# A change to a kernel

A Trainium2 kernel in raw Bass. Each change is traced through the code before it is run; then its result is given, and at the end why.

## The inputs

From the reference program:

~~~python
D_MODEL = 1024
BATCH = 1
SEQ = 1024
DEPTH = 1
GRID_W = 64
CTX_LEN = 256
N_MOD = 6
EPS = 1e-6
RW_HEAD_DIM = 64
RW_HEADS = (D_MODEL // 2) // RW_HEAD_DIM
RW_WIDTH = RW_HEADS * RW_HEAD_DIM
RW_DECAY_LORA = 64
RW_AAA_LORA = 64
RW_GATE_LORA = 128
RW_GN_EPS = 1e-5 * RW_HEAD_DIM
CONV_K = 3
HG_KEY_DIM = 64
HG_VAL_DIM = 64
HG_HEADS = (D_MODEL // 2) // HG_VAL_DIM
HG_KWIDTH = HG_HEADS * HG_KEY_DIM
HG_VWIDTH = HG_HEADS * HG_VAL_DIM
HG_CHUNK = 32
D_MIX = RW_WIDTH + HG_VWIDTH
IN_SPLITS = (RW_WIDTH, RW_WIDTH, RW_WIDTH, 2 * RW_DECAY_LORA, 2 * RW_AAA_LORA, RW_GATE_LORA,
             HG_KWIDTH, HG_KWIDTH, HG_KWIDTH, HG_VWIDTH, HG_VWIDTH)
P_IN = sum(IN_SPLITS)
N_EXPERTS = 64
N_GROUPS = 8
TOPK_GROUPS = 4
TOP_K = 8
D_EXPERT = D_MODEL // 4
D_SHARED = D_MODEL // 4
ROUTE_SCALE = 2.5
MOE_BLOCK = 256
CONV_WIDTH = 4
MIX_WIDTH = 2 * D_MODEL
ATT_HEAD_DIM = 64
ATT_WIDTH = MIX_WIDTH // 4
ATT_HEADS = ATT_WIDTH // ATT_HEAD_DIM
Q_BLOCK = 128
SSD_HEAD_DIM = 64
def setup_inputs(seed=0):
    out = dict(first_inputs(seed))
    for name, value in second_inputs(seed + 1).items():
        if name != "x":
            out[name + "_2"] = value
    return out
def setup_inputs(seed=0):
    import zlib
    import numpy as np
    out = dict(_drawn_inputs(seed))
    spreads = {}
    factors = {'rw_lnx_g': 2.978,
     'rw_lnx_b': 5.606,
     'hg_norm_g': 2.914,
     'q_norm_g_2': 8.0,
     'k_norm_g_2': 8.0,
     'ssd_conv_b_2': 3.518,
     'lru_b_a_2': 63.082,
     'lru_b_x_2': 29.348}
    for name, (base, spread) in spreads.items():
        noise = np.random.default_rng([zlib.crc32(name.encode()), seed]).standard_normal(out[name].shape)
        drawn = base * np.exp(spread * noise) if base else spread * noise
        out[name] = jnp.asarray(drawn.astype(out[name].dtype))
    for name, factor in factors.items():
        out[name] = (out[name] * factor).astype(out[name].dtype)
    return out
~~~

## The kernel

This version passes the check below. Parts that the changes do not touch are left out, as marked.

~~~python
from contextlib import ExitStack
import concourse.bass as bass
from concourse import mybir
import numpy as np
F32 = mybir.dt.float32
F32R = mybir.dt.float32r
BF16 = mybir.dt.bfloat16
I32 = mybir.dt.int32
U32 = mybir.dt.uint32
ALU = mybir.AluOpType
ACT = mybir.ActivationFunctionType
AX = mybir.AxisListType
P = 128
BANK = 512
D = 1024
KD = D // P
SEQ = 1024
CTX = 256
TOK = CTX + SEQ
GRID_W = 64
GRID_H = SEQ // GRID_W
# ... lines 22 to 32 left out
LAT_TILES = SEQ // P
# ... lines 34 to 40 left out
N_EXPERTS = 64
# ... lines 42 to 51 left out
SSD_CHUNKS = SEQ // P
# ... lines 53 to 73 left out
class Stage:
# ... lines 75 to 82 left out
    def sb(self, name, shape, dt=F32):
        return self.ctx.enter_context(self.nc.sbuf_tensor(f"{self.name}_{name}", shape, dt))
    def psum(self, name, shape):
        return self.ctx.enter_context(self.nc.psum_tensor(f"{self.name}_{name}", shape, F32))
# ... lines 87 to 98 left out
def constant_tiles(nc, ctx):
    def sb(name, shape):
        return ctx.enter_context(nc.sbuf_tensor(name, shape, F32))
# ... lines 102 to 110 left out
def make_constants(nc, pool, c):
    def keep(ap, pattern, base, mult, op=ALU.is_ge):
# ... lines 113 to 214 left out
def project_first(nc, consts, x, cx, mods, norm_g, w, par, rw, hg):
# ... lines 216 to 229 left out
    C = float(np.exp(-0.5))
    RC, HC = HALF // RW_CHUNK, HALF // HG_CHUNK
    sources = [[(cx[0:P], 1), (cx[P:2 * P], 1), (x[0:P], 0), (x[P:2 * P], 0), (x[2 * P:3 * P], 0), (x[3 * P:3 * P + 64], 0)],
               [(x[320 + j * P:min(320 + (j + 1) * P, SEQ)], 0) for j in range(6)]]
    NT = 6
    with Stage(nc, "front") as st:
# ... lines 236 to 301 left out
        def latent(n):
            return (slice(CTX, HALF), slice(0, HALF - CTX)) if n < QT else (slice(0, HALF), slice(HALF - CTX, SEQ))
# ... lines 304 to 327 left out
        def _(sp):
# ... lines 329 to 333 left out
            def rows_x(half, j):
                src, idx = sources[half][j]
# ... lines 336 to 339 left out
            def norm_rows(half):
                rows = [(gain, norm_g.rearrange("(o e) -> o e", o=1))]
                for idx in ((0, 1) if half == 0 else (0,)):
                    rows += [(row_scale[idx], mods[idx:idx + 1, D:2 * D]), (row_shift[idx], mods[idx:idx + 1, 0:D])]
# ... lines 344 to 431 left out
        def _(pe):
            def turn(half):
# ... lines 434 to 436 left out
                for j, (src, idx) in enumerate(sources[half]):
# ... lines 438 to 521 left out
        def _(act):
# ... lines 523 to 525 left out
            def norm(half):
                for j in range(NT + 1):
                    t = half * NT + j
                    if j < NT:
                        src, idx = sources[half][j]
# ... lines 531 to 660 left out
        def _(dve):
            def norm(half):
                dve.wait_ge(rows_loaded, 16 * (5 if half == 0 else 8))
                for idx in ((0, 1) if half == 0 else (0,)):
                    op = nc.vector.scalar_tensor_tensor(row_scale[idx], row_scale[idx], 1.0, gain, ALU.add, ALU.mult)
                dve.drain()
                for j in range(NT + 1):
                    t = half * NT + j
                    if j < NT:
                        src, idx = sources[half][j]
# ... lines 671 to 677 left out
                        nc.vector.scalar_tensor_tensor(yb[0:size, t % 2], xb[0:size, t % 2], part[:, 2:3], row_scale[idx][0:size],
                                                       ALU.mult, ALU.mult).then_inc(scaled, 1)
                        dve.drain()
                        nc.vector.tensor_tensor(yb[0:size, t % 2], yb[0:size, t % 2], row_shift[idx][0:size], ALU.add).then_inc(y_made, 1)
# ... lines 682 to 844 left out
def rwkv_mix(nc, consts, rw, par, mix):
# ... lines 846 to 850 left out
    A, R, B, K, V = 0, 1, 2, 0, 1
    with Stage(nc, "rwmix") as st:
# ... lines 853 to 861 left out
        S, faded = each("S", [P, 2, 2, 2, HEAD]), each("faded", [P, 2, 2, HEAD])
        y2, sq = (each(n, [P, 2, 2, HEAD]) for n in ("y2", "sq"))
        yacc = each("yacc", [P, LAT_TILES // 2, 2 * P])
        yn, res = each("yn", [P, 2, P]), each("res", [P, 2 * P])
# ... lines 866 to 883 left out
        def slots(n):
# ... lines 885 to 921 left out
        order = [(n, p) for n in range(TILES + 1) for p in slots(n)]
# ... lines 923 to 1003 left out
        def _(pe):
            def body(n, p, u, b):
# ... lines 1006 to 1102 left out
                elif p == "back":
# ... lines 1104 to 1107 left out
                    for e in range(2):
                        op = nc.tensor.transpose(b[:, 0, span(TT_AT + e * P, P)], yn[u][:, e, :], consts["ident"][:, :])
# ... lines 1110 to 1162 left out
        def _(dve):
# ... lines 1164 to 1166 left out
            def body(n, p, u, b):
# ... lines 1168 to 1230 left out
                elif p == "norm":
# ... lines 1232 to 1234 left out
                    nc.vector.tensor_tensor(yn[u][:].rearrange("p e (h v) -> p h e v", h=2), y2[u][:],
# ... lines 1236 to 1284 left out
def hgrn_mix(nc, consts, hg, par, mix):
# ... lines 1286 to 1304 left out
    with Stage(nc, "hgmix") as st:
# ... lines 1306 to 1308 left out
        g = st.sb("g", [P, QT, SEQ])
# ... lines 1310 to 1313 left out
        yacc = st.sb("yacc", [P, QT, SEQ])
# ... lines 1315 to 1631 left out
def output_route(nc, consts, mix, w, resid, mods, norm_g, router_w, router_b, yn, sh_w, tb, table, total):
    GE = N_EXPERTS // N_GROUPS
# ... lines 1634 to 1636 left out
    with Stage(nc, "out1") as st:
# ... lines 1638 to 1641 left out
        x, y = st.sb("x", [P, 3, D]), tb["xg"][:, :, 0:D]
        gained, gain, scale, shift = (rows[:, j, :] for j in range(4))
        ms = st.sb("ms", [P, 2, 4])
        rw = st.sb("rw", [P, KD, N_EXPERTS])
        rb = st.sb("rb", [P, N_EXPERTS])
        score = st.sb("score", [P, 2, N_EXPERTS])
        sel, left = st.sb("sel", [P, N_EXPERTS]), st.sb("left", [P, N_EXPERTS])
# ... lines 1649 to 1651 left out
        before, base = st.sb("before", [P, P]), st.sb("base", [P, N_EXPERTS])
        chosen, sofar = st.sb("chosen", [P, 3, N_EXPERTS]), st.sb("sofar", [P, 3, N_EXPERTS])
        gates = st.sb("gates", [P, NT, N_EXPERTS])
        pick, place = st.sb("pick", [P, N_EXPERTS]), st.sb("place", [P, 2, TOP_K])
# ... lines 1656 to 1672 left out
        def _(sp):
# ... lines 1674 to 1682 left out
            def gates_of(t):
                sp.wait_ge(gates_made, t + 1)
                sp.dma_start(yn[t * P:(t + 1) * P, D:], gates[:, t, :]).then_inc(gates_stored, 16)
# ... lines 1686 to 1699 left out
            sp.dma_start(rb[:, :], router_b.rearrange("(o e) -> o e", o=1).broadcast_to([P, N_EXPERTS])).then_inc(router_loaded, 16)
# ... lines 1701 to 1705 left out
            for i in range(NT):
                sp.wait_ge(x1_made, i + 1)
                sp.dma_start(total[PART + i * P:PART + (i + 1) * P, :], x[:, i % 3, :]).then_inc(x_stored[i % 3], 16)
# ... lines 1709 to 1715 left out
                sp.dma_start(yn[i * P:(i + 1) * P, 0:D], y[:, i % 2, :]).then_inc(y_stored[i % 2], 16)
                if i + 3 < NT:
                    residual(i + 3)
                for j in range(2, SPOTS):
                    sp.dma_start(total[j * PART + i * P:j * PART + (i + 1) * P, :], none[:, :]).then_inc(none_sent, 16)
# ... lines 1721 to 1729 left out
            sp.wait_ge(none_sent, 16 * (SPOTS - 2) * NT)
        @block.gpsimd
        def _(pool):
            nc.gpsimd.iota(empty[:].rearrange("p (a l) -> p a l", l=QUARTER), [[0, P // QUARTER], [1, QUARTER]], base=SEQ,
                           channel_multiplier=0, allow_small_or_imprecise_dtypes=True)
            nc.gpsimd.memset(none[:, :], 0.0)
            nc.gpsimd.iota(base[:, :], [[SEQ, N_EXPERTS]], base=1, channel_multiplier=0, allow_small_or_imprecise_dtypes=True)
# ... lines 1737 to 1742 left out
        def _(pe):
            def rank(t):
# ... lines 1745 to 1747 left out
                op = nc.tensor.matmul(pr[:, 0:N_EXPERTS], before[:, :], chosen[:, t % 3, :], start=True, stop=(t == 0))
                if t >= 1:
                    op = nc.tensor.matmul(pr[:, 0:N_EXPERTS], consts["ones"][:, :], sofar[:, t % 3, :], start=False, stop=True)
# ... lines 1751 to 1772 left out
            def logit(t):
# ... lines 1774 to 1778 left out
                for k in range(KD):
                    op = nc.tensor.matmul(pl[:, 0:N_EXPERTS], h2[:, k, t * P:(t + 1) * P], rw[:, k, :],
# ... lines 1781 to 1808 left out
        def _(act):
# ... lines 1810 to 1826 left out
            def sigmoid(t):
# ... lines 1828 to 1830 left out
                nc.scalar.activation(score[:, t % 2, :], pl[:, 0:N_EXPERTS], ACT.Sigmoid).then_inc(scored, 1)
# ... lines 1832 to 1850 left out
        def _(dve):
# ... lines 1852 to 1867 left out
            def choose(t):
# ... lines 1869 to 1904 left out
                nc.vector.reduce_sum(tot[:, 0:1], left[:, :], axis=AX.X)
# ... lines 1906 to 1909 left out
            def places(t):
                dve.wait_ge(counted, t + 1)
                nc.vector.tensor_tensor(pick[:, :], pr[:, 0:N_EXPERTS], base[:, :], ALU.add).then_inc(ranked, 1)
# ... lines 1913 to 1939 left out
                if i == 4:
                    dve.wait_ge(iotas, 1)
                if i >= 3:
                    choose(i - 3)
                if i >= 4:
                    places(i - 4)
                if i < NT - 1:
                    norm(i)
            for t in range(NT - 3, NT):
                choose(t)
                places(t - 1)
            places(NT - 1)
SPOTS = 4
QUARTER = P // SPOTS
QUADS = (SEQ * TOP_K + (QUARTER - 1) * N_EXPERTS + N_EXPERTS - TOP_K) // QUARTER // SPOTS + 1
PART = SEQ + QUARTER
OWNERS = QUADS + 4
PLACES = 5 * P * P
PLACED = 6
IN_FLIGHT = 8
EXPERTS_AHEAD = 4
DOWN_AHEAD = 7
def place_tokens(nc, pool, tb, table, t):
    pool.wait_ge(tb["placed"], t + 1)
    for r in range(TOP_K):
        n = t * TOP_K + r
        if n >= IN_FLIGHT:
            pool.wait_ge(tb["sent"][n % IN_FLIGHT], 16 * (n // IN_FLIGHT))
        nc.gpsimd.indirect_dma_start(table, bass.IndirectOffsetOnAxis(ap=tb["to"][:, n:n + 1], axis=0), tb["tok"][:, t:t + 1], None)\
            .then_inc(tb["sent"][n % IN_FLIGHT], 16)
def shared_expert(nc, consts, total, wdn, exp_w, gain, yn, tb, table):
    MT = D_EXPERT // P
    NE = N_EXPERTS
    QUARTER_BITS = QUARTER.bit_length() - 1
    SPOT_BITS = SPOTS.bit_length() - 1
    with Stage(nc, "shared") as st:
        wgu, h2, pgu = tb["sh_wgu"], tb["h2"], tb["ps"]
        wd = st.sb("wd", [P, MT, D])
        sg = st.sb("sg", [P, 2, BANK])
        hid = st.sb("hid", [P, MT, SEQ])
        cnt = st.sb("cnt", [P, 2, NE])
        cnt_i = st.sb("cnt_i", [P, 2, NE], I32)
        nb, end, start, one = (st.sb(n, [P, NE]) for n in ("nb", "end", "start", "one"))
        cmp = st.sb("cmp", [P, SPOTS, NE])
        lane, behind = st.sb("lane", [P, SPOTS]), st.sb("behind", [P, 1])
        own = st.sb("own", [P, 5, SPOTS])
        row = st.sb("row", [P, SPOTS], U32)
        places = st.sb("places", [P, P])
        y = st.sb("y", [P, LAT_TILES, D])
        gain_row = st.sb("gain_row", [P, D])
        pd = st.psum("pd", [P, 4, BANK])
        loaded, gu_ready, sg_ready, hid_ready, y_ready, y_used = (
            st.sem(n) for n in ("loaded", "gu_ready", "sg_ready", "hid_ready", "y_ready", "y_used"))
        iotas, counted, row_made, own_made, turned, places_turned = (
            st.sem(n) for n in ("iotas", "counted", "row_made", "own_made", "turned", "places_turned"))
        fetched, FETCHED = tb["sent"][0], 16 * (LAT_TILES * TOP_K // IN_FLIGHT + SPOTS)
        y_stored, gain_loaded = st.sem("y_stored"), st.sem("gain_loaded")
        st.sems.extend(tb["sent"] + [tb["placed"], tb["sh_loaded"]])
        block = st.block()
        parts = [(m, h) for h in range(SEQ // BANK) for m in range(MT)]
        BEGUN = MT
        DOWN = LAT_TILES * (D // BANK)
        own_row, place_rows = pgu[0:1, 0, 0, :], pgu[:, 0, 1, 0:P]
        @block.sync
        def _(sp):
            def expert(e):
                if e:
                    sp.sem_inc(tb["loaded"][e], 16)
                for j in range(2):
                    sp.dma_start(tb["exp_wgu"][:, e, :, j, :], exp_w[j][e].rearrange("(k p) m -> p k m", p=P)).then_inc(tb["loaded"][e], 16)
            sp.dma_start(wd[:], wdn.rearrange("(k p) m -> p k m", p=P)).then_inc(loaded, 16)
            sp.dma_start(gain_row[:, :], gain.broadcast_to([P, D])).then_inc(gain_loaded, 16)
            expert(0)
            sp.wait_ge(gu_ready, len(parts))
            for e in range(1, tb["exp_wgu"].shape[1]):
                expert(e)
            for t in range(LAT_TILES):
                sp.wait_ge(y_used, 2 * (t + 1))
                sp.dma_start(total[t * P:(t + 1) * P, :], y[:, t, :]).then_inc(y_stored, 16)
            sp.wait_ge(y_stored, 16 * LAT_TILES)
# ... lines 2020 to 2025 stand in the diff
                pool.wait_ge(tb["sent"][u], 16 * (LAT_TILES * TOP_K // IN_FLIGHT))
            pool.wait_ge(row_made, 1)
            for j in range(SPOTS):
                nc.gpsimd.indirect_dma_start(places[:, j * QUARTER:(j + 1) * QUARTER], None, table.rearrange("(b l) c -> b (l c)", l=QUARTER),
# ... lines 2030 to 2036 stand in the diff
            nc.tensor.matmul(pd[:, 1, 0:NE], consts["ones"][:, :], tb["counts"][:, :], start=True, stop=True).then_inc(counted, 1)
            for c in range(BEGUN):
                pe.sem_inc(gu_ready, 1)
            for c in range(BEGUN, len(parts)):
                m, h = parts[c]
                pe.wait_ge(hid_ready, c - 1)
                for j in range(2):
                    for k in range(KD):
                        op = nc.tensor.matmul(pgu[:, c % 2, j, :], wgu[:, j, k, m * P:(m + 1) * P],
                                              h2[:, k, h * BANK:(h + 1) * BANK], start=(k == 0), stop=(k == KD - 1))
                op.then_inc(gu_ready, 1)
            pe.wait_ge(loaded, 16)
            pe.wait_ge(hid_ready, len(parts))
            pe.wait_ge(own_made, 1)
            for j in range(SPOTS):
                op = nc.tensor.transpose(own_row[:, j * P:(j + 1) * P], own[:, 0, j:j + 1], consts["ident"][:, :])
            op.then_inc(turned, 1)
            for c in range(DOWN):
                t, h = c // 2, c % 2
                if c >= 4:
                    pe.wait_ge(y_used, c - 3)
                for k in range(MT):
                    op = nc.tensor.matmul(pd[:, c % 4, :], hid[:, k, t * P:(t + 1) * P],
                                          wd[:, k, h * BANK:(h + 1) * BANK], start=(k == 0), stop=(k == MT - 1))
                op.then_inc(y_ready, 1)
                if c == DOWN // 4:
                    pe.wait_ge(fetched, FETCHED)
                    nc.tensor.transpose(place_rows, places[:, :], consts["ident"][:, :]).then_inc(places_turned, 1)
        @block.scalar
        def _(act):
            for c in range(len(parts)):
                act.wait_ge(gu_ready, c + 1)
                if c >= 2:
                    act.wait_ge(hid_ready, c - 1)
                nc.scalar.activation(sg[:, c % 2, :], pgu[:, c % 2, 0, :], ACT.Silu).then_inc(sg_ready, 1)
        @block.vector
        def _(dve):
            def hidden(c):
                m, h = parts[c]
                dve.wait_ge(sg_ready, c + 1)
                nc.vector.tensor_tensor(hid[:, m, h * BANK:(h + 1) * BANK], sg[:, c % 2, :], pgu[:, c % 2, 1, :],
                                        ALU.mult).then_inc(hid_ready, 1)
            nc.vector.memset(one[:, :], 1.0)
            for j in range(SPOTS):
                nc.vector.memset(behind[j * QUARTER:(j + 1) * QUARTER, :], float(j * PART))
            for c in range(BEGUN):
                hidden(c)
            dve.wait_ge(counted, 1)
            nc.vector.tensor_scalar(cnt[:, 0, :], pd[:, 1, 0:NE], float(QUARTER - 1), None, ALU.add)
            dve.drain()
            nc.vector.tensor_copy(cnt_i[:, 0, :], cnt[:, 0, :])
            dve.drain()
            nc.vector.tensor_scalar(cnt_i[:, 1, :], cnt_i[:, 0, :], QUARTER_BITS, None, ALU.logical_shift_right)
            dve.drain()
            nc.vector.tensor_copy(cnt[:, 1, :], cnt_i[:, 1, :])
            dve.drain()
            nc.vector.tensor_scalar(nb[:, :], cnt[:, 1, :], 1.0, None, ALU.max)
            dve.drain()
            nc.vector.tensor_tensor_scan(end[:, :], one[:, :], nb[:, :], 0.0, ALU.mult, ALU.add)
            dve.drain()
            nc.vector.tensor_tensor(start[:, :], end[:, :], nb[:, :], ALU.subtract)
            dve.wait_ge(iotas, 1)
            nc.vector.tensor_tensor(cmp[:], over(end[:, :], SPOTS), last_of(lane[:, :], NE), ALU.is_le)
            dve.drain()
            nc.vector.tensor_scalar(cnt[:, 0, :], start[:, :], -1.0, 0.0, ALU.add, ALU.max)
            nc.vector.reduce_sum(own[:, 1, :], cmp[:], axis=AX.X)
            dve.drain()
            nc.vector.tensor_copy(cnt_i[:, 0, :], cnt[:, 0, :])
            nc.vector.tensor_scalar(own[:, 0, :], own[:, 1, :], float(NE - 1), None, ALU.min).then_inc(own_made, 1)
            nc.vector.tensor_tensor(cmp[:], cmp[:], over(nb[:, :], SPOTS), ALU.mult)
            dve.drain()
            nc.vector.tensor_scalar(tb["done"][0:1, :], cnt_i[0:1, 0, :], SPOT_BITS, None, ALU.logical_shift_right)
            nc.vector.reduce_sum(own[:, 2, :], cmp[:], axis=AX.X)
            nc.vector.scalar_tensor_tensor(own[:, 3, :], own[:, 1, :], float(SEQ // QUARTER), lane[:, :], ALU.mult, ALU.add)
            dve.drain()
            nc.vector.tensor_tensor(own[:, 4, :], own[:, 3, :], own[:, 2, :], ALU.subtract)
            dve.drain()
            nc.vector.tensor_copy(row[:, :], own[:, 4, :]).then_inc(row_made, 1)
            for c in range(BEGUN, len(parts)):
                hidden(c)
            dve.wait_ge(turned, 1)
            nc.vector.tensor_copy(tb["owner"][0:1, :].rearrange("o (j b) -> o j b", j=SPOTS),
                                          own_row.rearrange("o (j b) -> o j b", j=SPOTS)[:, :, 0:OWNERS])
            dve.wait_ge(gain_loaded, 16)
            for c in range(DOWN):
                t, at = c // 2, slice(c % 2 * BANK, (c % 2 + 1) * BANK)
# ... lines 2123 to 2130 stand in the diff
                dve.wait_ge(y_ready, c + 1)
                nc.vector.tensor_tensor(y[:, t, at], pd[:, c % 4, :], gain_row[:, at], ALU.mult).then_inc(y_used, 1)
def routed_experts(nc, consts, yn, tb, routed, gain, total):
    NB = QUADS
    MT = D_EXPERT // P
    WS = EXPERTS_AHEAD
    WD = DOWN_AHEAD
    BS = 4
    CH = 4
    KC = KD // CH
    STEP = CH + MT
    R = 4
    assert MT == 2 and STEP * BS % R == 0
    with Stage(nc, "routed") as st:
        wgu = tb["exp_rows"]
        wd = st.sb("wd", [P, WD, MT, D])
        fixed = st.sb("fixed", [P, R, SPOTS - 1, D])
        gate = st.sb("gate", [P, BS])
        idx = tb["idx"]
        yidx = [st.sb(f"yidx{u}", [P, 1], U32) for u in range(2)]
        xg = tb["xg"]
        x = st.sb("x", [P, 2, KD, P])
        hid = consts["hg_from"][:].rearrange("p d t -> p (d t)")
        hT = st.sb("hT", [P, MT, P])
        gain_row = st.sb("gain_row", [P, D])
        y = consts["rw_mask"][:].rearrange("p (u m) e t -> p u (m e t)", u=2)
        p_x = st.psum("p_x", [P, 2, BANK])
        p_gu = st.psum("p_gu", [P, BANK])
        p_h = st.psum("p_h", [P, BANK])
        p_y = st.psum("p_y", [P, 2, BANK])
        loaded = tb["loaded"]
        st.sems.extend(loaded)
        second_loaded = [st.sem(f"second_loaded{w}") for w in range(WD)]
        gathered, idx_made = tb["gathered"], tb["idx_made"]
        st.sems.extend(gathered + [idx_made])
        scattered = tb["scattered"]
        st.sems.extend(scattered)
        (x_turned, x_made, first_copied, others_copied, chunk_done, sg_made, hid_made, h_turned, hT_made, gate_made, yidx_made, y_made) = (
            st.sem(n) for n in ("x_turned", "x_made", "first_copied", "others_copied", "chunk_done", "sg_made", "hid_made", "h_turned",
                                "hT_made", "gate_made", "yidx_made", "y_made"))
        gain_loaded = st.sem("gain_loaded")
        gather_turn, scatter_turn = st.sem("gather_turn"), st.sem("scatter_turn")
        block = st.block()
        def turns(body):
            for j in range(NB):
                body(j, j % BS, j // BS)
        def begins(j):
            return isinstance(j, int) and j == 0
        def ends(j):
            return isinstance(j, int) and j == NB - 1
        def owner(eng, j, spot):
            return eng.value_load(tb["owner"][0:1, bass.ds(j + spot * OWNERS, 1)], min_val=0, max_val=N_EXPERTS - 1)
        def uses(r, b):
            return r * (BS // 2) + (b // 2 + 1)
        def up_step(j, c):
            return j * STEP + c
        def down_step(j, m):
            return NB * STEP + m if ends(j) else j * STEP + (STEP + CH + m)
        def place_of(b, c):
            return (b * STEP + c) % R
        def spot(s):
            return slice(s * P // SPOTS, (s + 1) * P // SPOTS)
        @block.sync
        def _(sp):
            def first(e, w):
                for j in range(2):
                    sp.dma_start(tb["exp_wgu"][:, w, :, j, :], routed[j][bass.ds(e, 1)].rearrange("o (k p) m -> p (o k) m", p=P))\
                        .then_inc(loaded[w], 16)
            def second(e, w):
                sp.dma_start(wd[:, w], routed[2][bass.ds(e, 1)].rearrange("o (k p) m -> p (o k) m", p=P)).then_inc(second_loaded[w], 16)
            def next_first(e, before, w):
                quad = sp.value_load(tb["done"][0:1, bass.ds(before + 1, 1)], min_val=0, max_val=NB - 2)
                sp.wait_ge(chunk_done, quad * STEP + CH)
                first(e, w)
            def next_second(e, before, w):
                quad = sp.value_load(tb["done"][0:1, bass.ds(before + 1, 1)], min_val=0, max_val=NB - 2)
                sp.wait_ge(chunk_done, quad * STEP + 2 * STEP)
                second(e, w)
            sp.dma_start(gain_row[:, :], gain.broadcast_to([P, D])).then_inc(gain_loaded, 16)
            for w in range(1, WD):
                sp.sem_inc(second_loaded[w], 16)
            for w in range(WS):
                second(w, w)
            for e in range(WS, N_EXPERTS):
                next_first(e, e - WS, e % WS)
                if e < WD:
                    second(e, e)
                else:
                    next_second(e, e - WD, e % WD)
        @block.gpsimd
        def _(pool):
            def gather(j, b, r):
                pool.wait_ge(idx_made, j + 1)
                if not isinstance(j, int) or j >= 2:
# ... lines 2225 to 2231 stand in the diff
                pool.wait_ge(yidx_made, j + 1)
                if not isinstance(j, int) or j >= 1:
# ... lines 2234 to 2240 stand in the diff
                    gather(j + 3, (b + 3) % BS, r + (b + 3) // BS)
                if not begins(j):
                    scatter(j - 1, (b - 1) % BS, r + (b - 1) // BS)
            turns(body)
            scatter(NB - 1, BS - 1, NB // BS - 1)
            for u in range(2):
                pool.wait_ge(scattered[u], 16 * (NB // 2))
                pool.wait_ge(gathered[u], 16 * (NB // 2))
        @block.tensor
        def _(pe):
            def turn(j, b, r):
                pe.wait_ge(gathered[b % 2], 16 * uses(r, b))
                if not begins(j):
                    pe.wait_ge(x_made, j)
                for k in range(KD):
                    op = nc.tensor.transpose(p_x[:, k // 4, (k % 4) * P:(k % 4 + 1) * P], xg[:, b % 2, k * P:(k + 1) * P],
                                             consts["ident"][:, :])
                op.then_inc(x_turned, 1)
            def copies(g):
                pe.wait_ge(first_copied, g + 1)
                pe.wait_ge(others_copied, g + 1)
            def up(j, b):
                e = owner(pe, j, 0)
                pe.wait_ge(x_made, j + 1)
                if not begins(j):
                    pe.wait_ge(hid_made, j)
                for c in range(CH):
                    copies(up_step(j, c))
                    for k in range(c * KC, (c + 1) * KC):
                        cols = slice((k - c * KC) * BANK, (k - c * KC + 1) * BANK)
                        for s in range(SPOTS):
                            w = wgu[:, bass.ds(e % WS, 1), k * BANK:(k + 1) * BANK] if s == 0 else fixed[:, place_of(b, c), s - 1, cols]
                            op = nc.tensor.matmul(p_gu[spot(s), :], x[:, b % 2, k, spot(s)], w, start=(k == 0), stop=(k == KD - 1))
                    op.then_inc(chunk_done, 3 if begins(j) and c == CH - 1 else 1)
            def down(j, b):
                e = owner(pe, j, 0)
                pe.wait_ge(hT_made, j + 1)
                if not begins(j):
                    pe.wait_ge(y_made, j)
                for m in range(MT):
                    copies(down_step(j, m))
                    at = place_of(0, m) if ends(j) else place_of(b + 1, CH + m)
                    for h in range(2):
                        cols = slice(h * BANK, (h + 1) * BANK)
                        for s in range(SPOTS):
                            w = wd[:, bass.ds(e % WD, 1), m, cols] if s == 0 else fixed[:, at, s - 1, cols]
                            op = nc.tensor.matmul(p_y[spot(s), h, :], hT[:, m, spot(s)], w, start=(m == 0), stop=(m == MT - 1))
                    op.then_inc(chunk_done, 1)
            turn(0, 0, 0)
            def body(j, b, r):
                if not ends(j):
                    turn(j + 1, (b + 1) % BS, r + (b + 1) // BS)
                up(j, b)
                if not begins(j):
                    down(j - 1, (b - 1) % BS)
                pe.wait_ge(hid_made, j + 1)
                if not begins(j):
                    pe.wait_ge(hT_made, j)
                for k in range(MT):
                    op = nc.tensor.transpose(p_h[:, k * P:(k + 1) * P], hid[:, k * P:(k + 1) * P], consts["ident"][:, :])
                op.then_inc(h_turned, 1)
            turns(body)
            down(NB - 1, BS - 1)
        @block.scalar
        def _(act):
            def rows(j, b):
                act.wait_ge(x_turned, j + 1)
                if not isinstance(j, int) or j >= 2:
                    act.wait_ge(chunk_done, up_step(j - 2, CH - 1) + 1)
                nc.scalar.copy(x[:, b % 2].rearrange("p k t -> p (k t)"), p_x[:].rearrange("p b n -> p (b n)")).then_inc(x_made, 1)
            def up_owner(j):
                e, last = owner(act, j, 1), owner(act, j, SPOTS - 1)
                for w in range(WS):
                    act.wait_ge(loaded[w], (last + (WS - w)) // WS * 32 + (16 if w else 0))
                return e
            def up_copy(e, j, b, c):
                g = up_step(j, c)
                if not isinstance(j, int) or g >= R:
                    act.wait_ge(chunk_done, g - (R - 1))
                nc.scalar.copy(fixed[:, place_of(b, c), 0, :],
                               wgu[:, bass.ds(e % WS, 1), c * D:(c + 1) * D].rearrange("p o n -> p (o n)"))\
                    .then_inc(first_copied, 3 if begins(j) and c == CH - 1 else 1)
            def down_copies(j, b):
                es = owner(act, j, 1), owner(act, j, 2)
                last = owner(act, j, SPOTS - 1)
                for w in range(WD):
                    act.wait_ge(second_loaded[w], (last + (WD - w)) // WD * 16 + (16 if w else 0))
                for m in range(MT):
                    act.wait_ge(chunk_done, down_step(j, m) - (R - 1))
                    at = place_of(0, m) if ends(j) else place_of(b + 1, CH + m)
                    for s in (1, 2)[:2 - m]:
                        op = nc.scalar.copy(fixed[:, at, s - 1, :], wd[:, bass.ds(es[s - 1] % WD, 1), m, :].rearrange("p o n -> p (o n)"))
# ... lines 2333 to 2357 left out
        def _(dve):
            def indices(j, b):
                nc.vector.tensor_copy(idx[b][:, :], tb["slots"][:, bass.ds(j, 1), 0]).then_inc(idx_made, 1)
            def gates(es, j, b):
                dve.wait_ge(x_turned, j + 1)
                for s in range(SPOTS):
                    op = nc.vector.tensor_copy(gate[spot(s), b:b + 1], xg[spot(s), b % 2, bass.ds(es[s] + D, 1)])
                op.then_inc(gate_made, 1)
            def up_copies(es, j, b, c):
# ... lines 2367 to 2372 left out
                for s in (2, 3):
                    op = nc.vector.tensor_copy(fixed[:, place_of(b, c), s - 1, :],
                                               wgu[:, bass.ds(es[s] % WS, 1), c * D:(c + 1) * D].rearrange("p o n -> p (o n)"))
                op.then_inc(others_copied, 3 if begins(j) and c == CH - 1 else 1)
            def down_copies(j, b):
# ... lines 2378 to 2380 left out
                for m in range(MT):
                    dve.wait_ge(chunk_done, down_step(j, m) - (R - 1))
                    at = place_of(0, m) if ends(j) else place_of(b + 1, CH + m)
                    for s, e in tuple(zip((2, 3), es))[1 - m:]:
                        op = nc.vector.tensor_copy(fixed[:, at, s - 1, :], wd[:, bass.ds(e % WD, 1), m, :].rearrange("p o n -> p (o n)"))
# ... lines 2386 to 2392 left out
            def place(j, b, r):
                if not isinstance(j, int) or j >= 2:
                    dve.wait_ge(scattered[b % 2], 16 * (uses(r, b) - 1))
                nc.vector.tensor_copy(yidx[b % 2][:, :], tb["slots"][:, bass.ds(j, 1), 1]).then_inc(yidx_made, 1)
            indices(2, 2)
            es = [owner(dve, 0, s) for s in range(SPOTS)]
# ... lines 2399 to 2401 left out
            def body(j, b, r):
                es = [owner(dve, j + 1, s) for s in range(SPOTS)]
# ... lines 2404 to 2438 left out
def moe_block(nc, consts, i, s):
    mods = s["mods"]
    gain = mods[0:1, 5 * D:6 * D]
    with ExitStack() as ctx:
        def sb(name, shape, dt=F32):
            return ctx.enter_context(nc.sbuf_tensor("moe_" + name, shape, dt))
        tb = {"slots": sb("slots", [P, QUADS + 4, 2]), "owner": sb("owner", [1, SPOTS * OWNERS], I32),
              "done": sb("done", [1, N_EXPERTS], I32), "counts": sb("counts", [P, N_EXPERTS]), "tok": sb("tok", [P, LAT_TILES]),
              "to": sb("to", [P, LAT_TILES * TOP_K], U32),
              "sent": [ctx.enter_context(nc.semaphore(f"rows_sent{u}")) for u in range(IN_FLIGHT)],
              "placed": ctx.enter_context(nc.semaphore("rows_placed")), "xg": sb("xg", [P, 2, D + N_EXPERTS]),
              "idx": [sb(f"idx{b}", [P, 1], U32) for b in range(4)], "idx_made": ctx.enter_context(nc.semaphore("idx_made")),
              "scattered": [ctx.enter_context(nc.semaphore(f"scattered{u}")) for u in range(2)],
              "gathered": [ctx.enter_context(nc.semaphore(f"gathered{u}")) for u in range(2)]}
# ... lines 2453 to 2459 left out
        tb["sh_loaded"] = ctx.enter_context(nc.semaphore("sh_loaded"))
        tb["loaded"] = [ctx.enter_context(nc.semaphore(f"exp_loaded{w}")) for w in range(EXPERTS_AHEAD)]
        with nc.psum_tensor("moe_ps", [P, 2, 2, BANK], F32) as ps:
            tb["ps"] = ps
            output_route(nc, consts, s["mix"], i["w_out"][0], i["x"][0], mods, i["norm2_g"][0], i["router_w"][0], i["router_b"][0],
                         s["yn"], [i["sh_w_gate"][0], i["sh_w_up"][0]], tb, s["table"], s["total"])
            shared_expert(nc, consts, s["total"], i["sh_w_down"][0], [i["exp_w_gate"][0], i["exp_w_up"][0]], gain,
                          s["yn"], tb, s["table"])
        routed_experts(nc, consts, s["yn"], tb,
# ... lines 2469 to 2487 left out
def attention(nc, consts, proj, at, mix, next_loads):
# ... lines 2489 to 2499 left out
    with Stage(nc, "attn") as st:
        q, qc, k, kc = (st.sb(n, [P, 4, SEQ], F32R) for n in ("q", "qc", "k", "kc"))
# ... lines 2502 to 2504 left out
        zg = st.sb("zg", [P, 2, SEQ])
        p = st.sb("p", [P, 4, SEQ])
        pT = st.sb("pT", [P, 6, NT, P])
        res = st.sb("res", [P, 2, SEQ])
        after = st.sb("after", [P, P])
# ... lines 2510 to 2670 left out
def causal_conv(nc, dve, out, x, taps, bias):
    nc.vector.tensor_scalar(out, x, taps[:, CONV_WIDTH - 1:CONV_WIDTH], bias, ALU.mult, ALU.add)
    for j in range(1, CONV_WIDTH):
        dve.drain()
        nc.vector.scalar_tensor_tensor(out[:, j:], x[:, :SEQ - j], taps[:, CONV_WIDTH - 1 - j:CONV_WIDTH - j],
                                       out[:, j:], ALU.mult, ALU.add)
class SsdFirst:
    def __init__(self, nc, ctx):
        def sb(name, shape):
            return ctx.enter_context(nc.sbuf_tensor("ssd_" + name, shape, F32))
# ... lines 2681 to 2683 left out
        self.da = sb("da", [SSD_HEADS, 2, SEQ])
        self.dskip, self.ng = sb("dskip", [P, XT]), sb("ng", [P, XT])
        self.rows_loaded, self.x_loaded, self.z_loaded, self.da_loaded, self.small = (
            ctx.enter_context(nc.semaphore("ssd_" + n)) for n in ("rows_loaded0", "x_loaded0", "z_loaded0", "da_loaded", "small"))
# ... lines 2688 to 2710 left out
def ssd_mix(nc, consts, first, proj, sd, mix):
    XT, G, HG = SSD_WIDTH // P, SSD_GROUPS, SSD_HEADS // SSD_GROUPS
    N = SSD_CHUNKS
    with Stage(nc, "ssd") as st:
# ... lines 2715 to 2727 left out
        px, py, pst = (st.psum(n, [P, 2, BANK]) for n in ("px", "py", "pst"))
# ... lines 2729 to 2855 left out
        def _(act):
# ... lines 2857 to 2875 left out
            def root(p):
# ... lines 2877 to 2880 left out
                nc.scalar.activation(both, pb[:, :], ACT.Ln, bias=eps[:, 0:1], scale=float(G) / SSD_WIDTH).then_inc(var_made, 1)
# ... lines 2882 to 2960 left out
def project_second(nc, consts, total, last_g, h, norm_g, w, par, proj, at, sd, mix):
# ... lines 2962 to 2975 left out
    parts = chunks(SEQ)
    with Stage(nc, "pre") as st:
        a_high, a_low = (st.sb(n, [P, KD, SEQ], F32R) for n in ("a_high", "a_low"))
        wt = st.sb("wt", [P, 2, KD, P])
        w_high, w_low = (st.sb(n, [P, 2, KD, P], F32R) for n in ("w_high", "w_low"))
        xb, yb = st.sb("xb", [P, 2, SEQ]), st.sb("yb", [P, 2, SEQ])
        xv = st.sb("xv", [P, 2, SEQ])
        xl, z, xc = (st.sb(n, [P, SEQ]) for n in ("xl", "z", "xc"))
        buf = [st.sb(f"buf{j}", [P, SEQ]) for j in range(6)]
# ... lines 2985 to 2989 left out
        wide = st.sb("wide", [P, 6, SEQ])
# ... lines 2991 to 3035 left out
        def _(sp):
# ... lines 3037 to 3079 left out
            def sums_of(t):
                for j in range(SPOTS):
                    sp.dma_start(parts_t[t % 2][j], total[j * PART + t * P:j * PART + (t + 1) * P, :]).then_inc(parts_ready[t % 2], 16)
# ... lines 3083 to 3132 left out
        def _(pool):
# ... lines 3134 to 3136 left out
            def pair(t):
                pool.wait_ge(parts_ready[t % 2], 16 * SPOTS * (t // 2 + 1))
# ... lines 3139 to 3150 left out
        def _(pe):
# ... lines 3152 to 3158 left out
            def sums_of(t):
                pe.wait_ge(parts_ready[t % 2], 16 * SPOTS * (t // 2 + 1))
                for a in range(2):
                    if t >= 1:
                        pe.wait_ge(xg_made, 2 * t - 1 + a)
                    for j in range(SPOTS - 1):
                        if j == 2:
                            pe.wait_ge(paired, t + 1)
                        op = nc.tensor.matmul(ps[:, a, BANK:2 * BANK], consts["ident"][:, :], parts_t[t % 2][j][:, a * BANK:(a + 1) * BANK],
                                              start=(j == 0), stop=(j == SPOTS - 2))
# ... lines 3169 to 3448 left out
def two_blocks(nc, i, out):
    def dram(name, shape):
        return nc.dram_tensor(name, shape, F32, kind="Internal").ap()
    rw = {"abrk": dram("rw_abrk", (2, 4, WID, TOK)), "bg": dram("rw_bg", (2, WID, SEQ))}
# ... lines 3453 to 3460 left out
    hg["g"] = dram("hg_g", (WID, SEQ))
    s = {
        "table": dram("table", (PLACES, 1)), "mods": dram("mods", (2, N_MOD * D)), "yn": dram("yn", (SEQ, D + N_EXPERTS)),
        "total": dram("total", (SPOTS * PART, D)), "mix": dram("mix", (D, SEQ)),
        "h": dram("h", (SEQ, D)), "rw": rw, "hg": hg,
        "proj2": dram("proj2", (D_IN, SEQ)), "mix2": dram("mix2", (MIX2, SEQ)),
        "at": {n: dram("at_" + n, (HEADS, rows, SEQ)) for n, rows in (("q", 2 * HEAD), ("qc", 4), ("k", HEAD), ("kc", HEAD + 4))},
        "sd": {"xbc": dram("sd_xbc", (SSD_CONV, SEQ)), "dt": dram("sd_dt", (SSD_HEADS, SEQ)),
               "acs": dram("sd_acs", (SSD_HEADS, SEQ))},
# ... lines 3470 to 3480 left out
_OUTS = [((1, SEQ, D), "float32")]
# ... lines 3482 to 3497 left out
~~~

## The check

Each version is built for the chip and then run in the instruction-level simulator with its race detector on. The run must end, and the outputs must be finite and agree with the reference within bounds. A version can fail by a data race, a semaphore race, a deadlock, NaN or inf, wrong values, a read of memory that it has not written, or a refusal by the build. The simulator fills memory that was never written with NaN and refuses most reads of bytes that still belong to an earlier tile. The race detector takes semaphore waits and drains, with what follows from them, as order. Queue order serves between TensorE's matmuls and transposes, except in the row-tile case below; on another engine it does not order a compute instruction's write after an earlier compute instruction's read, whatever the distance. It also counts as data races, when nothing orders them, two engines on one PSUM bank and 32-partition quadrant, reads included; two matmuls from different row tiles of one tiling mode into one bank and quadrant; and two Pool instructions in which different Q7 cores both read or both write the same 16 partitions, the cores being counted from each operand's start partition. A wait on an engine's compute instruction covers its earlier compute instructions. Most reads of SBUF or PSUM bytes last written under another tensor's name are refused, padding included.

## Change 1, to the kernel above

~~~diff
--- before.py
+++ after.py
@@ -2020,6 +2020,7 @@
         @block.gpsimd
         def _(pool):
             nc.gpsimd.iota(lane[:, :], [[1, SPOTS]], base=0, channel_multiplier=SPOTS, allow_small_or_imprecise_dtypes=True).then_inc(iotas, 1)
+            nc.gpsimd.memset(tb["xg"][:, :, D:D + N_EXPERTS], 0.0)
             for t in range(PLACED, LAT_TILES):
                 place_tokens(nc, pool, tb, table, t)
             for u in range(IN_FLIGHT):
@@ -2030,7 +2031,8 @@
                                              bass.IndirectOffsetOnAxis(ap=row[:, j:j + 1], axis=0)).then_inc(fetched, 16)
             for b in range(2):
                 pool.wait_ge(tb["idx_made"], b + 1)
-                nc.gpsimd.indirect_dma_start(tb["xg"][:, b, :], None, yn, bass.IndirectOffsetOnAxis(ap=tb["idx"][b][:, :], axis=0))\
+                nc.gpsimd.indirect_dma_start(tb["xg"][:, b, :], None, yn, bass.IndirectOffsetOnAxis(ap=tb["idx"][b][:, :], axis=0),
+                                             bounds_check=SEQ - 1, oob_is_err=False)\
                     .then_inc(tb["gathered"][b], 16)
         @block.tensor
         def _(pe):
@@ -2123,8 +2125,11 @@
                 if c == DOWN // 4 + 1:
                     dve.wait_ge(places_turned, 1)
                     some = place_rows[:, 0:QUADS + 4]
-                    nc.vector.tensor_scalar(tb["slots"][:, :, 0], some, float(SEQ - 1), None, ALU.min)
-                    nc.vector.tensor_scalar(tb["slots"][:, :, 1], some, behind[:, 0:1], None, ALU.add)
+                    nc.vector.tensor_scalar(tb["slots"][:, :, 0], some, float(SEQ), float(SPOTS * PART), ALU.is_ge, ALU.mult)
+                    dve.drain()
+                    nc.vector.scalar_tensor_tensor(tb["slots"][:, :, 1], some, behind[:, 0:1], tb["slots"][:, :, 0], ALU.add, ALU.add)
+                    dve.drain()
+                    nc.vector.tensor_copy(tb["slots"][:, :, 0], some)
                     dve.drain()
                     for b in range(2):
                         nc.vector.tensor_copy(tb["idx"][b][:, :], tb["slots"][:, b, 0:1]).then_inc(tb["idx_made"], 1)
@@ -2225,7 +2230,8 @@
                     pool.wait_ge(x_turned, j - 1)
                     pool.wait_ge(gate_made, j - 1)
                 pool.sem_inc(gather_turn, 1)
-                nc.gpsimd.indirect_dma_start(xg[:, b % 2, :], None, yn, bass.IndirectOffsetOnAxis(ap=idx[b][:, :], axis=0))\
+                nc.gpsimd.indirect_dma_start(xg[:, b % 2, :], None, yn, bass.IndirectOffsetOnAxis(ap=idx[b][:, :], axis=0),
+                                             bounds_check=SEQ - 1, oob_is_err=False)\
                     .then_inc(gathered[b % 2], 16)
             def scatter(j, b, r):
                 pool.wait_ge(y_made, j + 1)
@@ -2234,7 +2240,8 @@
                     pool.wait_ge(scattered[(b - 1) % 2], 16 * uses(r + (b - 1) // BS, (b - 1) % BS))
                 pool.sem_inc(scatter_turn, 1)
                 nc.gpsimd.indirect_dma_start(total, bass.IndirectOffsetOnAxis(ap=yidx[b % 2][:, :], axis=0),
-                                             y[:, b % 2, :], None, compute_op=ALU.add).then_inc(scattered[b % 2], 16)
+                                             y[:, b % 2, :], None, compute_op=ALU.add,
+                                             bounds_check=SPOTS * PART - 1, oob_is_err=False).then_inc(scattered[b % 2], 16)
             gather(2, 2, 0)
             def body(j, b, r):
                 if not isinstance(j, int) or j + 3 < NB:
~~~

### Trace

1. The hunks, in order.
 - Shared stage, Pool: a new `memset` of `tb["xg"][:, :, D:D + N_EXPERTS]`, columns 1024..1087 of both slots, without an increment.
 - Shared stage, Pool: the first two gathers get `bounds_check=SEQ - 1` (1023) and `oob_is_err=False`.
 - Shared stage, DVE: `slots[:, :, 0]` holds a pad offset first, then `some`; `slots[:, :, 1]` becomes `some + behind + offset`. Two drains and one instruction are added. The PSUM read is of `pgu[:, 0, 1, 0:84]`.
 - Routed stage, Pool: `gather` gets the same bound, on `xg`, `idx`, `gathered`.
 - Routed stage, Pool: `scatter` into `total` gets `SPOTS * PART - 1`.

2. Constants. QUARTER = 32, PART = 1056, SPOTS * PART = 4224. QUADS = (8192 + 1984 + 56) // 32 // 4 + 1 = 319 // 4 + 1 = 80, so `some` has 84 columns. `xg` is [P, 2, 1088].

3. Which value marks a pad? `empty` is an iota with `base=SEQ` and inner pattern `[1, QUARTER]`, so it holds 1024..1055. The DMA that fills the table from it is left out, but the old `min` with 1023 and the spare 32 rows of each part agree with such pads. A real entry is a token, 0..1023.

4. Index arithmetic. Token 700 in spot 2: the offset is 0, slot 1 is 700 + 2112 = 2812, slot 0 is 700. Pad 1024 in spot 0: the offset is 4224, slot 1 is 5248. Pad 1055 in spot 3: 1055 + 3168 + 4224 = 8447. The least pad index 5248 exceeds 4223, and the greatest real index 1023 + 3168 = 4191 is within the bound. In the gather a pad is at least 1024, above 1023. All are exact in fp32 and in U32. Real rows land as before.

5. Order on DVE. The first new instruction writes slot 0, a drain follows, `scalar_tensor_tensor` reads it and writes slot 1, a second drain follows, then `tensor_copy` overwrites slot 0. The write after read is closed by that drain, and the existing third drain precedes the `idx` copies. `behind` was set at the head of the block, many drains earlier.

6. Legality on DVE. The two-scalar form of `tensor_scalar` already appears as `-1.0, 0.0, ALU.add, ALU.max`. `scalar_tensor_tensor` has one tensor from PSUM (`some`) and one from SBUF. The Trainium skill's PSUM page permits at most one tensor input from PSUM, and pointer scalars do not count, so the operands are legal. Outputs go to SBUF, fp32, stride 2 elements.

7. PSUM bank. `place_rows` lies in bank (0, 1) of `pgu`. Does PE or ACT touch that bank during the longer DVE read? DVE waits `places_turned` first. After that transpose PE writes only `pd`. ACT reads `pgu[:, c % 2, 0, :]`, a different bank, and DVE has passed `gu_ready`-dependent `hidden(3)` by then. No overlap.

8. Are skipped rows of `xg` ever read unwritten? Turn 0 transposes `xg[:, 0, k*128..]`, columns 0..1023, on all 128 partitions. `output_route` uses `y = tb["xg"][:, :, 0:D]` with `y[:, i % 2, :]` stored for i = 0..7, so both slots were filled in all partitions under the same tensor name. Those values are finite. `gates` reads `xg[spot(s), b % 2, es[s] + D]`, columns 1024..1087, first written by the new memset. So a pad in blocks 0 and 1 reads old `y` and a gate of 0. In block 2, a pad in slot 0 reads what block 0 left there, finite too. In block 79, slot 1, the same holds.

9. Can a stale pad spoil a real token? Tokens are columns of `x` and `p_h` and rows of `p_gu` and `p_y`, and the contraction is over features. The transpose against `ident` is harmless with finite data. A pad row only yields its own row of `y`, and the scatter drops it. A block of pads alone contributes nothing. The dummy rows 1024..1055 of each part are now not added to, and `sums_of` reads only `j * PART + t * P` up to row 1023 of a part. No real value changes.

10. Counts. Each gather and scatter still carries one increment of 16, `gathered[b]` reaches 16 from the shared stage and the routed loop keeps its 40 uses per slot. The Trainium skill does not say what a skipped row does to completion; on its DMA page SWDGE has all 16 engines post their increment whatever the transfer shape, and a dropped row does not remove the DMA. The wait in `pool.wait_ge(gathered[u], 16 * (NB // 2))` is 640 for 40 gathers per slot.

11. Order of scatters. Accumulation still waits for the previous one by `pool.wait_ge(scattered[(b - 1) % 2], ...)`. The skipping removes accesses and adds none. Within one DMA, real targets differ because each spot has its own part and a token occurs once per expert.

12. The memset against the gather: both write columns 1024..1087. Does anything order them? The memset has no increment and no drain, and the `iotas` increment belongs to the instruction before it. After it Pool issues `place_tokens` for t = 6, 7, that is n = 48..63, each with `.then_inc(tb["sent"][n % IN_FLIGHT], 16)`. Pool then waits for `sent[u]` at 16 * 8 = 128 for all u, which includes those later DMAs. The gathers are issued after that and after `idx_made`, which follows `fetched`, again from DMAs issued behind the memset on Pool.

13. Is that chain enough? A wait on an engine's instruction covers earlier ones of that engine; the DMAs awaited are Pool instructions behind the memset, whose descriptors the Q7 cores write. The caution is the GPSIMD page of the Trainium skill: consecutive Pool instructions are no barrier between cores, and cores 0 and 1 generate the descriptors. If completion of a Pool-issued DMA is not taken to cover earlier Pool compute, a write-write race between memset and gather remains. The check's statement favours coverage, since the wait is on a later Pool instruction's increment. This closes with a residue of doubt.

14. The memset against later readers: DVE `gates` comes in the next stage, behind `x_turned` and `gathered` and the stage's end. Against earlier users of `xg`: `output_route` touched columns 0..1023 only as `y`, disjoint from the memset. Iota and memset both start at partition 0, so Q7 cores keep to their own partitions.

15. Weighing. Index arithmetic, operand legality, initialisation and semaphore counts all close. The riskiest new access is the undrained memset followed by a gather onto the same columns; `pool.wait_ge(tb["sent"][u], 16 * (LAT_TILES * TOP_K // IN_FLIGHT))` is the line that closes it, through DMAs issued behind it. A pass is expected, with a data race as the main alternative.

Verdict before the run: it passes the check (chance of passing: 69 in 100).

### Result

The version failed with a data race.

~~~text
RaceCondition: Single-core race (core 0)
WRITE(moe_xg) without proper synchronization with prior op WRITE(moe_xg) which is Pool instruction #816, but this WRITE is only synchronized with Pool instructions through #815. The current op is SDMA packets on SWDGE queue 0 (qPoolDynamic) engines 0,1,2,3,4,5,6,7,8,9,10,11,12,13,14,15 (#68 on engine 0).
Prior Instruction I-23959 :  PL Memset out=[dt.float32@moe_xg_set+1024:[[2176, 128], [1088, 2], [1, 64]]] mode=Const constant=0 
Current Instruction I-24050 :  PL DMACopy out=[dt.float32@moe_xg_set:[[2176, 128], [1, 1088]]] in=[dt.float32@yn_set:[[1088, 1024], [1, 1088]], dt.uint32@moe_idx0_set:[[1, 128], [1, 1]], R[Pool_val_1023_24048]] queue=qPoolDynamic mode=Copy oob_is_err=False cce_op=AluOpType.bypass single_packet=False ant_dge_precooked=False  update:S[gathered0]+=16
~~~

## Trying a fix

Step 13's residual race: the gather into `moe_xg` (I-24050) overwrites the memset (I-23959), Pool #816, while its waits reach only #815, the `iota` carrying `iotas`. The `sent` counts cover DMAs, not #816. A repair must count the memset in an awaited semaphore; the `iotas`-to-`idx_made` chain exists.

~~~diff
--- before.py
+++ after.py
@@ -2021,5 +2021,5 @@
         def _(pool):
             nc.gpsimd.iota(lane[:, :], [[1, SPOTS]], base=0, channel_multiplier=SPOTS, allow_small_or_imprecise_dtypes=True).then_inc(iotas, 1)
-            nc.gpsimd.memset(tb["xg"][:, :, D:D + N_EXPERTS], 0.0)
+            nc.gpsimd.memset(tb["xg"][:, :, D:D + N_EXPERTS], 0.0).then_inc(iotas, 1)
             for t in range(PLACED, LAT_TILES):
                 place_tokens(nc, pool, tb, table, t)
@@ -2098,5 +2098,5 @@
             dve.drain()
             nc.vector.tensor_tensor(start[:, :], end[:, :], nb[:, :], ALU.subtract)
-            dve.wait_ge(iotas, 1)
+            dve.wait_ge(iotas, 2)
             nc.vector.tensor_tensor(cmp[:], over(end[:, :], SPOTS), last_of(lane[:, :], NE), ALU.is_le)
             dve.drain()
~~~

DVE now waits for both Pool increments before `cmp`, and its later `idx_made` increments carry that order back to Pool ahead of both gathers. The count is 2 from two unconditional instructions, and the memset waits for nothing, so no deadlock arises. No space is added. The remaining risk is a fault hidden behind the first one, in the skipped rows or the bounded scatter, neither of which the run had reached. Chance of passing: 86 in 100.

The patched version passed the check.

The passing run confirms that the memset is ordered ahead of both gathers, and that the check finds no second fault behind the race; the patched version was not run on a chip. The patch cures the fault. DVE's `cmp` now also waits for a memset whose bytes it does not read. "A repair must count the memset in an awaited semaphore" is too strong: the check also takes drains as order.

## Why change 1 failed

The deciding rule: a wait on a DMA's completion shows that its data has landed, not that a Pool compute instruction issued earlier, with no wait for it and no drain before the DMA, has finished. It is read from the message's count; the GPSIMD page agrees in part, since consecutive Pool instructions are no barrier between cores. Before the change, no printed line but the gathers wrote columns 1024 to 1087, so no Pool compute write there had to be ordered before them.

On a chip, a memset landing late would zero gates just gathered. Many DMA round trips lie between, but none is shown to hold cores 2 to 7, so harm there is unclear (not run).

The trace in hindsight. Step 13 went wrong. Steps 12 and 13 found the exact pair and asked the right question, but step 13 then leaned towards closing it with "the wait is on a later Pool instruction's increment". That treated `.then_inc(tb["sent"][n % IN_FLIGHT], 16)` as an engine instruction's completion. It is posted by the SDMA engines when their data lands. The check's sentence about an engine's instruction covering earlier ones was stretched to DMAs without support.

The printed code showed the gap. The only Pool compute increment near the memset is `.then_inc(iotas, 1)`, and in the failing version it belongs to the instruction before it. The patched version gives the memset an increment of its own and has DVE wait for 2. The GPSIMD page cited in step 13 warns that core k starts the next instruction once its own share is done, and that a pair of Q7 cores generates the descriptors. On that page's account alone, completed DMAs therefore do not show that the other cores have finished their share of the memset.

Step 15 repeats the error when it calls the `pool.wait_ge(tb["sent"][u], ...)` line the one that closes the pair. The deciding parts of steps 4 and 10 hold on recount: the pad indices 5248 to 8447 against the bound 4223, and the 40 gathers per slot.

To carry over. When a Pool compute instruction, such as a memset, without increment or drain is added ahead of Pool-issued DMAs on the same bytes, look for a drain or for a wait on its own or a later Pool compute increment. Completion semaphores of DMAs issued behind it do not cover it.
